# A change to a kernel

A Trainium2 kernel in raw Bass. Each change is traced through the code before it is run; then its result is given, and at the end why.

## The inputs

From the reference program:

~~~python
D_MODEL = 2048
BATCH = 1
SEQ = 512
DEPTH = 2
DEC_BATCH = 8
DEC_SEQ = 8
PAST_LEN = 1024
PAGE_SIZE = 128
N_A_LAYERS = DEPTH // 2
N_B_LAYERS = DEPTH - N_A_LAYERS
D_CONV = D_MODEL
CONV_WIDTH = 3
N_HEADS = 16
Q_LORA_RANK = 512
KV_LORA_RANK = 512
QK_NOPE_DIM = 128
QK_ROPE_DIM = 64
V_HEAD_DIM = 128
D_ATTN = N_HEADS * V_HEAD_DIM
SOFTMAX_SCALE = (QK_NOPE_DIM + QK_ROPE_DIM) ** -0.5
ROPE_THETA = 10000.0
RMS_EPS = 1e-6
Q_BLOCK = 128
kernel_name = "yoco_shortconv_mla_step"
_drawn_inputs = setup_inputs
def setup_inputs(seed: int = 0) -> dict:
    key = jax.random.key(seed)
    ks = jax.random.split(key, 26)
    f32 = jnp.float32
    n_pages = PAST_LEN // PAGE_SIZE
    n_used = DEC_BATCH * n_pages
    n_pool = n_used + max(1, n_used // 4)
    nrm = lambda k, shape, s: jax.random.normal(k, shape, f32) * s
    page_table = jax.random.permutation(ks[0], n_pool)[:n_used].reshape(DEC_BATCH, n_pages).astype(jnp.int32)
    return {
        'x_prompt': nrm(ks[1], (BATCH, SEQ, D_MODEL), 1.0),
        'x_sample': nrm(ks[2], (DEC_BATCH, DEC_SEQ, D_MODEL), 1.0),
        'state_conv': nrm(ks[3], (N_A_LAYERS, DEC_BATCH, CONV_WIDTH - 1, D_CONV), 1.0),
        'cache_ckv': nrm(ks[4], (n_pool, PAGE_SIZE, KV_LORA_RANK), 1.0),
        'cache_kpe': nrm(ks[5], (n_pool, PAGE_SIZE, QK_ROPE_DIM), 1.0),
        'page_table': page_table,
        'c_prompt': nrm(ks[6], (BATCH, D_MODEL), 1.0),
        'c_sample': nrm(ks[7], (DEC_BATCH, D_MODEL), 1.0),
        'w_ada': nrm(ks[8], (DEPTH, D_MODEL, 3 * D_MODEL), 0.5 * D_MODEL ** -0.5),
        'b_ada': nrm(ks[9], (DEPTH, 3 * D_MODEL), 0.02),
        'g_pre': 1.0 + nrm(ks[10], (DEPTH, D_MODEL), 0.02),
        'g_post': 1.0 + nrm(ks[11], (DEPTH, D_MODEL), 0.02),
        'conv_w_in': nrm(ks[12], (N_A_LAYERS, D_MODEL, 4 * D_CONV), D_MODEL ** -0.5),
        'conv_w': nrm(ks[13], (N_A_LAYERS, CONV_WIDTH, D_CONV), CONV_WIDTH ** -0.5),
        'conv_w_out': nrm(ks[14], (N_A_LAYERS, D_CONV, D_MODEL), D_CONV ** -0.5),
        'kv_g_in': 1.0 + nrm(ks[15], (D_MODEL,), 0.02),
        'kv_w_down': nrm(ks[16], (D_MODEL, KV_LORA_RANK + QK_ROPE_DIM), D_MODEL ** -0.5),
        'kv_g_latent': 1.0 + nrm(ks[17], (KV_LORA_RANK,), 0.02),
        'kv_w_up': nrm(ks[18], (KV_LORA_RANK, N_HEADS, QK_NOPE_DIM + V_HEAD_DIM), KV_LORA_RANK ** -0.5),
        'mla_w_in': nrm(ks[19], (N_B_LAYERS, D_MODEL, Q_LORA_RANK + D_ATTN), D_MODEL ** -0.5),
        'mla_g_q': 1.0 + nrm(ks[20], (N_B_LAYERS, Q_LORA_RANK), 0.02),
        'mla_w_uq': nrm(ks[21], (N_B_LAYERS, Q_LORA_RANK, N_HEADS * (QK_NOPE_DIM + QK_ROPE_DIM)), Q_LORA_RANK ** -0.5),
        'mla_w_out': nrm(ks[22], (N_B_LAYERS, D_ATTN, D_MODEL), D_ATTN ** -0.5),
    }
def setup_inputs(seed=0):
    import zlib
    import numpy as np
    out = dict(_drawn_inputs(seed))
    spreads = {}
    factors = {'g_post': 7.071, 'kv_g_in': 2.749, 'kv_g_latent': 2.977, 'mla_g_q': 8.0}
    for name, (base, spread) in spreads.items():
        noise = np.random.default_rng([zlib.crc32(name.encode()), seed]).standard_normal(out[name].shape)
        drawn = base * np.exp(spread * noise) if base else spread * noise
        out[name] = __import__('jax').numpy.asarray(drawn.astype(out[name].dtype))
    for name, factor in factors.items():
        out[name] = (out[name] * factor).astype(out[name].dtype)
    return out
~~~

## The kernel

This version passes the check below. Parts that the changes do not touch are left out, as marked.

~~~python
from contextlib import ExitStack
import numpy as np
import concourse.bass as bass
from concourse import mybir
F32 = mybir.dt.float32
F32R = mybir.dt.float32r
I32 = mybir.dt.int32
ALU = mybir.AluOpType
ACT = mybir.ActivationFunctionType
AX = mybir.AxisListType
P = 128
D = 2048
KT = D // P
TP = 512
NB, NS = 8, 8
TS = NB * NS
T = TP + TS
HALF = T // 2
H = 16
R = 512
# ... lines 21 to 23 left out
PAST, PAGE = 1024, 128
NPG = PAST // PAGE
POOL_PAGES = 80
BEGUN = 1
# ... lines 28 to 33 left out
CH = 1024
CH3 = 2 * 3 * P
CH2 = 2 * 2 * P
HK = KT // 2
PROD = 7
# ... lines 39 to 41 left out
NM = NB + 1
# ... lines 43 to 49 left out
PAIRS = KT // 2
W_PAIR = W_PLAIN + 4
W_KV = W_PAIR + PROD * (PAIRS - 1)
S_KV = W_PRE + 4 * (UNITS + PAIRS)
RAW_TURNS = W_PRE // 2 + UNITS + 2 + PAIRS - 1
PART_TURNS = 16 * (W_PRE // 2)
A21_TURNS = 16 * (FIRST8 // 8)
W_MLA = W_KV + W_THREE + 2 + 1
# ... lines 58 to 61 left out
W_GRP = W_MLA + 2 * (CT + H) + H // G
W_OUT = W_GRP + 6 * (H // G)
W_PAIR2 = W_OUT + 4
S_PAIRS = (W_PRE + 4 * UNITS, W_OUT + S_KV - W_KV)
RAW_BEFORE = [[W_PRE // 2 + UNITS + 2] * 2,
              [RAW_TURNS + len([c for c in range(W_KV, W_PAIR2) if c % 2 == s]) for s in range(2)]]
NEWP = NS // 2
PGC = PAGE + NEWP
PGT = (CT + 1) * PGC
PGW = PGT + R
_C = {}
_n = 0
for _name, _w in (("bada", 96), ("gpre", 2 * KT), ("gpost", 2 * KT), ("gin", KT), ("glat", CT), ("gq", CT),
                  ("cw", 3 * KT), ("c", KT * 32), ("state", KT * NB * 2), ("ident", P), ("ones", P),
# ... lines 76 to 80 left out
class Chunk:
    def __init__(self, c, k=0, i=None):
        self.c, self.k, self.i = c, k, i
    def __add__(self, d):
        return Chunk(self.c + d, self.k, self.i)
    def at(self, d=0):
        return self.c + d if self.i is None else self.i * self.k + (self.c + d)
    @property
    def slot(self):
        return self.c % 2
    def turns(self):
        first = self.c // 2 + 1 if self.c < W_PRE else (self.c - W_KV) // 2 + (RAW_TURNS + 1)
        return first if self.i is None else self.i * (self.k // 2) + first
    def src(self):
        return self.at() if self.c < W_PRE else self.at(S_KV - W_KV)
def build(nc, wstream, adastream, x_in, small_in, cos_in, sin_in, pages, ptab, wk_in, wv_in,
          y_out, cst_out, ckv_out, kpe_out, rope_park, y_park):
    with ExitStack() as ctx:
# ... lines 99 to 123 left out
        NAT_ODD = at("page_latent_odd", xo, [P, NPG, R])
        PGB = at("page_t_end", xo + 4608, [P, 2, PGT])
# ... lines 126 to 130 left out
        BH, BL = (at(f"b12_{n}", xo + i * HK * HALF, [P, HK, HALF], F32R) for i, n in enumerate(("hi", "lo")))
# ... lines 132 to 135 left out
        OH = at("operand_hi", po, [P, KT * T], F32R)
        OL = at("operand_lo", po + KT * T, [P, KT * T], F32R)
# ... lines 138 to 143 left out
        QLAT = at("q_lat", po + 14336, [P, CT, NB, P])
        QPS = at("q_rope_sample", po + 12544, [ROPE, NB, H, NS])
        PGA = at("page_t", po, [P, 6, PGT])
        OLS = at("sample_out_latent", po + 4096, [P, R])
        CKN = [at(f"new_latent_{n}", po + 4608 + i * R, [TS, R], F32R) for i, n in enumerate(("hi", "lo"))]
        NAT = at("page_latent", po + 5760, [P, NPG, R])
        NAT_LO = [at("page_latent_lo", po + 5760, [P, NPG, R], F32R), at("page_latent_odd_lo", xo, [P, NPG, R], F32R)]
# ... lines 151 to 161 left out
        PGA_ODD = [at("page_t_odd0", ao, [P, 3, PGT]), at("page_t_odd1", xo + 4608 + 2 * PGT, [P, 3, PGT])]
        PGB_ODD = at("page_t_end_odd", ao + 3 * PGT + 4, [P, 2, PGT])
# ... lines 164 to 174 left out
        PTB = at("page_ids", place(NB * NPG), [1, NB * NPG], I32)
        ro = place(T)
        PTS = [at(f"probs_t_sample_{n}", o, [P, NPG * P], F32R) for n, o in (("hi", po + 9856), ("lo", ro))]
        PTN = [at(f"probs_t_new_{n}", o, [TS, P], F32R) for n, o in (("hi", po + 10880), ("lo", ro + NPG * P))]
        R0 = at("rstd0", ro, [P, T])
        uo = place(TP + 8 + NB * (NS + 2))
        UP = at("u_prompt", uo, [P, TP + 2])
        US = at("u_sample", uo + TP + 8, [P, NB, NS + 2])
# ... lines 183 to 185 left out
        HI_AT = (xo + 4612 + 5 * PGT, xo + 4612 + 5 * PGT + R, xo + 4096, po + 11648, po + 13568, mo,
# ... lines 187 to 193 left out
        PRN = at("probs_new", to + PAST, [P, TS])
# ... lines 195 to 204 left out
        ADA_THIRD = at("ada_third", po + 4 * T, [P, 4, T])[:, :, HALF:HALF + 2 * P]
# ... lines 206 to 213 left out
        QPE_EARLY = at("q_rope_sample_early", xo + 2304, [ROPE, NB, H, NS])
# ... lines 215 to 217 left out
        def small(name, lo=0, n=None):
            o, w = _C[name]
            return SM[:, o + lo:o + (w if n is None else lo + n)]
# ... lines 221 to 227 left out
        def wait(eng, s, value):
            if not isinstance(value, int) or value > 0:
                eng.wait_ge(s, value)
# ... lines 231 to 239 left out
        def pair_operand(y, q, idx):
            return Chunk((W_PAIR, W_PAIR2)[y] + PROD * (q - 1) + idx)
        def pair_unit(y, q):
            n = UNITS - 1 + q + y * (PAIRS - 1)
            return n, (q + 1) % 2, n - 2 if q > 1 else UNITS - 1 + y * (PAIRS - 1)
        def pair_raw(y, q, slot):
            return 16 * (RAW_BEFORE[y][slot] + q)
        def pairs_parked(y, q):
            return 32 * (KT - 1) + 64 * (PAIRS * y + q)
        def part_block(t, kh, a, lo=0, n=HK):
            return t[:, :].rearrange("p (k a n) -> p k a n", a=2, n=HALF)[:, HK * kh + lo:HK * kh + lo + n, a, :]
        def rope_chunk(g):
            return Chunk(W_MIX + 5 * g + 4)
        def toks(ap):
            return ap.rearrange("p (b t) -> p b t", b=NB)
# ... lines 255 to 257 left out
        tables_landed = sem("tables_landed")
# ... lines 259 to 292 left out
        qlat_done, qlat_evac = sem("qlat_done"), sem("qlat_evac")
        score_done, bias_ready, exp_done, p_ready = sem("score_done"), sem("bias_ready"), sem("exp_done"), sem("p_ready")
        tr_done, pt_evac, pv_done, o_done = (sem(n) for n in ("tr_done", "pt_evac", "pv_done", "o_done"))
        nat_hi, nat_split = sem("nat_hi"), sem("nat_split")
        pgt_landed, end_landed, nat_landed = ([sem(f"{n}_landed{i}") for i in range(2)] for n in ("pgt", "end", "nat"))
        sq_ready, sqk_done, new_done, new_evac = sem("sq_ready"), sem("sqk_done"), sem("new_done"), sem("new_evac")
        s_bias, s_exp, s_norm = sem("s_bias"), sem("s_exp"), sem("s_norm")
        str_done, spt_v, spt_a, spv_done, ols_ready, olt_done, olt_evac = (
            sem(n) for n in ("str_done", "spt_v", "spt_a", "spv_done", "ols_ready", "olt_done", "olt_evac"))
        wv_landed = [sem(f"wv_landed{i}") for i in range(G)]
        so_done, so_evac = sem("so_done"), sem("so_evac")
        o_hi, o_ready = sem("o_hi"), sem("o_ready")
        wo = {k: [sem(f"wo_{k}{i}") for i in range(2)] for k in ("sq", "sq_used", "evac", "scaled")}
        normed, out_normed, yout_ready, y_added = sem("normed"), sem("out_normed"), sem("yout_ready"), sem("y_added")
# ... lines 307 to 312 stand in the diff
                if n.i is not None or n.c >= 2:
                    sp.wait_ge(w_lo_ready, n.at(-1))
                src = wstream[bass.ds(n.src(), 1), :, 0:width].rearrange("a p n -> p (a n)")
                sp.dma_start(WR[:, n.slot, 0:width], src).then_inc(raw_landed[n.slot], 16)
            def load_ada(blk, j, dst, landed):
                src = adastream[bass.ds(blk, 1), bass.ds(j, 1), :, :].rearrange("a b p n -> p (a b n)")
                sp.dma_start(dst, src).then_inc(landed, 16)
            sp.dma_start(SM[:, :], small_in).then_inc(small_landed, 16)
            for q in range(4):
                w = KT * T // 4
                sp.dma_start(X[:, q * w:(q + 1) * w], x_in[:, q * w:(q + 1) * w]).then_inc(x_landed[q], 16)
            sp.dma_start(PTB[:, :], ptab).then_inc(tables_landed, 16)
            def load_part(unit, part, dst, landed):
                sp.dma_start(dst, wstream[bass.ds(unit * 4 + (W_PRE + part), 1), :, :].rearrange("a p n -> p (a n)")).then_inc(landed, 16)
            load_w(Chunk(0), CH2)
            load_w(Chunk(1), CH2)
            for i in range(ADA0):
# ... lines 330 to 335 left out
                if 1 <= i < W_PRE - 1:
                    load_w(Chunk(i + 1), CH2)
# ... lines 338 to 343 left out
            for part, dst, landed in ((0, RA11, raw_landed[0]), (1, RA12, raw_landed[1])):
                sp.wait_ge(w_lo_ready, W_PRE - 1 + part)
                load_part(0, part, dst, landed)
            def load_mod(m, j):
                sp.wait_ge(ada_used, m * 8 + (8 * ADA0 - 2 + (j if j > 2 else (1, 2, 0)[j])))
                blk = m * 2 + (2 * ADA0 + j // 4)
                src = adastream[bass.ds(blk, 1), bass.ds(j % 4, 1), :, :].rearrange("a b p n -> p (a b n)")
                dst = ADA6[j % 3][:, :]
                if j % 3 == 2:
                    if isinstance(m, int) and m == 0:
                        sp.wait_ge(w_used, W_PRE)
                    src, dst = src.rearrange("p (k n) -> p k n", k=4), ADA_THIRD
                sp.dma_start(dst, src).then_inc(ada_landed[j % 3], 16)
            def park_y(m):
                sp.wait_ge(gate_done, m + 1)
                for a in range(2):
                    sp.dma_start(y_park[:, bass.ds(m * T + a * HALF, HALF)], Y[a][:, :]).then_inc(y_parked, 16)
# ... lines 361 to 383 left out
            with sp.Fori(1, KT - 1) as m:
# ... lines 385 to 408 left out
            sp.dma_start(COS[:, :], cos_in).then_inc(tables_landed, 16)
            sp.dma_start(SIN[:, :], sin_in).then_inc(tables_landed, 16)
            sp.wait_ge(gate_done, KT)
            sp.dma_start(cst_out, CST[:, :]).then_inc(stored, 16)
            def load_pair(y, q, part, dst, landed):
                sp.dma_start(dst, wstream[S_PAIRS[y] + 4 * q + part, :, :]).then_inc(landed, 16)
            def park_pair(y, q):
                v = pair_unit(y, q)[1]
                for j in range(2):
                    sp.wait_ge((co, wo)[y]["scaled"][j], q + 1)
                    for a, src in enumerate(((C11, C12), (C21, C22))[j]):
                        c = (2 * q + j) * T + a * HALF
                        sp.dma_start(y_park[:, c:c + HALF], src[v][:, :]).then_inc(y_parked, 16)
# ... lines 422 to 427 left out
            def pair_loads(y, q):
                n = pair_unit(y, q)[0]
                if q < PAIRS - 1:
# ... lines 431 to 435 left out
                    load_pair(y, q + 1, 2, RA21[:, :], a21_landed)
                    sp.wait_ge(w_lo_ready, pair_operand(y, q, 5).at(1))
                    load_pair(y, q + 1, 1, RA12, raw_landed[1])
                    park_pair(y, q - 1)
                    sp.wait_ge(w_lo_ready, pair_operand(y, q, 6).at(1))
                    load_pair(y, q + 1, 3, RA22[:, :], a22_landed)
            for q in range(1, PAIRS):
                pair_loads(0, q)
            for g, idx in enumerate((1, 2)):
                sp.wait_ge(w_used, pair_operand(0, PAIRS - 1, idx).at(1))
# ... lines 446 to 457 stand in the diff
            x_back(3)
            b1_back(12, 14)
            park_pair(0, PAIRS - 1)
            sp.wait_ge(y_parked, pairs_parked(0, PAIRS))
            b1_back(14, 16)
            for n in range(W_KV + 2, W_MLA + 2):
                load_w(Chunk(n))
                if n == W_MLA:
                    sp.wait_ge(x1_ready, KT)
                    sp.dma_start(y_out, X[:, :]).then_inc(x_parked, 16)
# ... lines 468 to 471 left out
            with sp.Fori(0, (W_MIX - W_MLA) // 2) as i:
                for k in range(2):
                    load_w(Chunk(W_MLA + 2 + k, 2, i))
            for g in range(H // G):
                for k in range(5):
                    load_w(Chunk(W_MIX + 2 + 5 * g + k))
                    if g and k == 2:
                        park_rope(g - 1)
            for n in range(W_REST + 2, W_REST + 5):
                load_w(Chunk(n))
# ... lines 482 to 486 left out
            for n in range(W_REST + 5, W_GRP + 2):
                load_w(Chunk(n))
            def load_wk(h, s):
                sp.dma_start(WK[s][:, :], wk_in[bass.ds(h, 1), :, :].rearrange("a p n -> p (a n)")).then_inc(wk_landed[s], 16)
            def load_rope(g, turns, s):
                sp.wait_ge(rope_parked[s], 64 * turns)
                for kind in range(4):
                    src = rope_park[kind, bass.ds(g, 1), :, :].rearrange("a (j r) n -> r (a j) n", j=G)
                    sp.dma_start(QPE[RH * kind:RH * kind + RH, :].bitcast(F32).rearrange("p (j n) -> p j n", j=G), src).then_inc(qpe_landed, 16)
            sp.wait_ge(w_used, W_GRP)
            load_rope(0, 1, 0)
# ... lines 498 to 518 stand in the diff
                if last:
                    sp.wait_ge(tables_landed, 48)
                    sp.wait_ge(w_used, W_OUT)
                    load_keys(0, 0)
                else:
                    sp.wait_ge(score_done, g * 16 + 16)
                    sp.wait_ge(rope_parked[1], 128)
                    load_rope(g + 1, 2, 0)
                for j in range(0 if last else G):
                    sp.wait_ge(qlat_done, g * G + (j + 1))
                    load_wk(g * G + (j + G), j)
            with sp.Fori(0, H // G - 1) as g:
# ... lines 531 to 544 stand in the diff
            for s in range(G):
                load_wv(s, s)
            with sp.Fori(1, H // G) as i:
                for s in range(G):
                    sp.wait_ge(so_done, i * G + (s + 1 - G))
                    load_wv(i * G + s, s)
            sp.wait_ge(olt_evac, NB + BEGUN)
            load_pair(1, 1, 2, RA21[:, :], a21_landed)
            load_pair(1, 1, 3, RS1[:, :], a21_landed)
            load_pair(1, 1, 3, RA22[:, :], a22_landed)
            load_w(Chunk(W_OUT + 2))
            load_w(Chunk(W_OUT + 3))
            sp.wait_ge(w_lo_ready, W_OUT + 3)
            load_pair(1, 1, 1, RA12, raw_landed[1])
            sp.wait_ge(w_lo_ready, W_OUT + 4)
            load_pair(1, 1, 0, RA11, raw_landed[0])
            for q in range(1, PAIRS):
                pair_loads(1, q)
            sp.wait_ge(y_parked, pairs_parked(1, PAIRS - 2))
            sp.dma_start(YA[:, :], y_park[:, 8 * T:11 * T]).then_inc(x_landed[2], 16)
            sp.dma_start(YM[:, :], y_park[:, 11 * T:12 * T]).then_inc(x_landed[2], 16)
            for g, idx in enumerate((1, 2)):
                sp.wait_ge(w_used, pair_operand(1, PAIRS - 1, idx).at(1))
                sp.dma_start(X1_ODD[:, 4 * g:4 * g + 4, :], tile_pairs(y_out)[:, 4 * g:4 * g + 4, 1, :]).then_inc(x_landed[g], 16)
            sp.wait_ge(w_used, pair_operand(1, PAIRS - 1, 4).at(1))
# ... lines 570 to 576 left out
            sp.wait_ge(stored, 16 * (2 + KT // 2))
            sp.wait_ge(y_added, 16 * (KT // 2))
        @block.gpsimd
        def _(pool):
            def rest(n, width=CH):
                pool.wait_ge(w_hi_ready, n.at(1))
                pool.tensor_tensor(WL[:, n.slot, 0:width], WR[:, n.slot, 0:width], WH[:, n.slot, 0:width].bitcast(F32),
                                   ALU.subtract).then_inc(w_lo_ready, 1)
            with pool.Fori(0, W_PRE // 2) as i:
                rest(Chunk(0, 2, i), CH2)
                rest(Chunk(1, 2, i), CH2)
            pool.wait_ge(w_lo_ready, W_KV + 2)
            assert (W_PAIR2 - W_KV) % 2
            with pool.Fori(0, (W_PAIR2 - W_KV) // 2 - 1) as i:
# ... lines 591 to 596 stand in the diff
                pool.wait_ge(out_normed, 2 * n + 1)
                pool.dma_start(y_out[:, c], B1[:, c], accum_op=ALU.add).then_inc(y_added, 16)
        @block.tensor
        def _(pe):
            def tile(n, p, ready=None, each=None, hi=OH, lo=OL, kts=KT, cols=P, split=2):
                per = kts // split
                last = None
                for q in range(split):
                    c = n + q
                    pe.wait_ge(w_hi_ready, c.at(1))
                    for kk in range(per):
                        k = q * per + kk
# ... lines 609 to 612 left out
                        for a in range(2):
                            for x in (hi, lo):
                                pe.matmul(PS[0:cols, 2 * p + a, 0:HALF], WH[:, c.slot, kk * cols:(kk + 1) * cols],
                                          x[:, k * T + a * HALF:k * T + (a + 1) * HALF],
                                          start=(k == 0 and x is hi), stop=False)
                    pe.wait_ge(w_lo_ready, c.at(1))
                    for kk in range(per):
                        k = q * per + kk
                        for a in range(2):
                            last = pe.matmul(PS[0:cols, 2 * p + a, 0:HALF], WL[:, c.slot, kk * cols:(kk + 1) * cols],
                                             hi[:, k * T + a * HALF:k * T + (a + 1) * HALF],
                                             start=False, stop=(k == kts - 1))
                    last.then_inc(w_used, 1)
            def three_tiles(n, i, ready, each=None):
                for w in (WH, WL):
                    pe.wait_ge(w_hi_ready if w is WH else w_lo_ready, n.at(1))
                    for kk in range(2):
                        k = 2 * i + kk
                        if w is WH:
# ... lines 632 to 634 left out
                        for t in range(3):
                            for a in range(2):
                                for x in (OH, OL) if w is WH else (OH,):
                                    last = pe.matmul(PS[:, 2 * t + a, 0:HALF], w[:, n.slot, (3 * kk + t) * P:(3 * kk + t + 1) * P],
                                                     x[:, k * T + a * HALF:k * T + (a + 1) * HALF],
                                                     start=(w is WH and k == 0 and x is OH),
                                                     stop=(w is WL and k == KT - 1))
# ... lines 642 to 652 left out
            def two_tiles(n, i):
                for w in (WH, WL):
                    pe.wait_ge(w_hi_ready if w is WH else w_lo_ready, n.at(1))
                    for kk in range(2):
                        k = 2 * i + kk
                        if w is WH:
                            pe.wait_ge(h_ready, k + 1)
                        for t in range(2):
                            for a in range(2):
                                bank = 2 * t + a if t + a < 2 else 7
                                for x in (OH, OL) if w is WH else (OH,):
                                    last = pe.matmul(PS[:, bank, 0:HALF], w[:, n.slot, (2 * kk + t) * P:(2 * kk + t + 1) * P],
                                                     x[:, k * T + a * HALF:k * T + (a + 1) * HALF],
                                                     start=(w is WH and k == 0 and x is OH),
                                                     stop=(w is WL and k == KT - 1))
                last.then_inc(w_used, 1)
            def product(c, hi, lo, bank, first, last):
                pe.wait_ge(w_hi_ready, c.at(1))
                for k in range(HK):
                    for x in (hi, lo):
                        pe.matmul(PS[:, bank, 0:HALF], WH[:, c.slot, k * P:(k + 1) * P], x(k),
                                  start=(first and k == 0 and x is hi), stop=False, skip_group_check=True)
                pe.wait_ge(w_lo_ready, c.at(1))
                for k in range(HK):
                    done = pe.matmul(PS[:, bank, 0:HALF], WL[:, c.slot, k * P:(k + 1) * P], hi(k),
# ... lines 678 to 728 left out
            def column_sums(added, n):
                for s in added:
                    pe.wait_ge(s, n + BEGUN)
# ... lines 732 to 735 left out
            def column_rstd(added, n, use):
                for s in added:
                    pe.wait_ge(s, n + BEGUN)
                for b, o in (*enumerate(TOKENS[3:], 3), *enumerate(TOKENS[:3])):
                    if b == 0:
                        pe.wait_ge(added[1], n + 1 + BEGUN)
# ... lines 742 to 748 left out
            def add_squares(ready, used, k, n, before=0):
# ... lines 750 to 753 left out
                last.then_inc(used[k % 2] if k < n - 1 else stat_done, 1)
            pe.sem_inc(pv_done, BEGUN)
# ... lines 756 to 773 left out
            with pe.Fori(1, KT - 1) as m:
                conv_units(m)
            unit(KT - 1, 0, [(0, 1, 2), (), (), (3, 4, 5), (), (), (6, 7)])
            def plain_part(c, banks, blocks, first, split, ready):
                pe.wait_ge(w_hi_ready, c.at(1))
                for (hi, lo), bank, halves_ready in zip(blocks, banks, ready):
                    for k in range(HK):
                        if k % (HK // 2) == 0:
                            pe.wait_ge(split, halves_ready[k // (HK // 2)])
                        for x in (hi, lo):
                            pe.matmul(PS[:, bank, 0:HALF], WH[:, c.slot, k * P:(k + 1) * P], x(k),
                                      start=(first and k == 0 and x is hi), stop=False, skip_group_check=True)
                pe.wait_ge(w_lo_ready, c.at(1))
                for (hi, lo), bank in zip(blocks, banks):
                    for k in range(HK):
                        last = pe.matmul(PS[:, bank, 0:HALF], WL[:, c.slot, k * P:(k + 1) * P], hi(k),
# ... lines 790 to 806 left out
            def pair_products(y, q):
# ... lines 808 to 812 left out
                elif q == 2:
                    for j in range(2):
                        pe.wait_ge((co, wo)[y]["evac"][j], 1 + BEGUN)
                else:
                    pe.wait_ge((co, wo)[y]["evac"][0], q - 1 + BEGUN)
# ... lines 818 to 838 left out
            for q in range(1, PAIRS):
                pair_products(0, q)
            column_rstd(co["sq_used"], PAIRS, 1)
            pe.wait_ge(part_evac, evacuated(UNITS - 2 + PAIRS, "c21"))
            for j in range(2):
                pe.wait_ge(co["evac"][j], KT // 2 + BEGUN)
            for i in range(W_THREE):
                three_tiles(Chunk(W_KV + i), i, xg_ready, each=lambda k: add_squares(xsq_ready, xsq_used, k, KT, KT // 2))
            pe.wait_ge(var_ready, 2)
            tile(Chunk(W_KV + W_THREE), 3)
            pe.wait_ge(kv_evac, 3)
            n = Chunk(W_KV + W_THREE + 2)
            pe.wait_ge(w_hi_ready, n.at(1))
            pe.wait_ge(w_lo_ready, n.at(1))
            for k in range(KT):
                for a in range(2):
                    for w, x in ((WH, OH), (WH, OL), (WL, OH)):
                        last = pe.matmul(PS[0:ROPE, 4 + a, 0:HALF], w[:, n.slot, k * ROPE:(k + 1) * ROPE],
                                         x[:, k * T + a * HALF:k * T + (a + 1) * HALF],
                                         start=(k == 0 and w is WH and x is OH), stop=(k == KT - 1 and w is WL))
                last.then_inc(xg_read if k < KT - 1 else w_used, 1)
            for i in range(CT // 2):
                for j in range(2):
                    pe.wait_ge(qa_evac[j], i + BEGUN)
# ... lines 863 to 865 left out
            def gate_tiles(i, n):
                for j in range(2):
                    pe.wait_ge(z1_evac[j], i + BEGUN)
                    tile(n + 2 * j, j)
            for j in range(2):
                pe.wait_ge(qa_evac[j], CT // 2 + BEGUN)
# ... lines 872 to 875 left out
            def rope_tiles(g, n):
# ... lines 877 to 879 left out
                for w in (WH, WL):
                    if w is WL:
                        pe.wait_ge(w_lo_ready, n.at(1))
                    for k in range(CT):
                        for p in range(2):
                            for a in range(2):
                                for x in (QNH, QNL) if w is WH else (QNH,):
                                    last = pe.matmul(PS[:, 4 + 2 * p + a, 0:HALF],
                                                     w[:, n.slot, k * 256 + p * P:k * 256 + (p + 1) * P],
                                                     x[:, k * T + a * HALF:k * T + (a + 1) * HALF],
                                                     start=(w is WH and k == 0 and x is QNH),
                                                     stop=(w is WL and k == CT - 1))
# ... lines 892 to 898 left out
            for j in range(2):
                pe.wait_ge(z1_evac[j], H // 2 + BEGUN)
            pe.wait_ge(rope_evac, H // G)
            with pe.Fori(0, H // G) as g:
                n = Chunk(W_GRP, 6, g)
                def key_tiles(nn, c):
                    pe.wait_ge(w_hi_ready, nn.at(1))
                    for w in (WH, WL):
                        if w is WL:
                            pe.wait_ge(w_lo_ready, nn.at(1))
                        for jj in range(2):
                            for k in range(CT):
                                for x in (CKH, CKL) if w is WH else (CKH,):
                                    last = pe.matmul(PS[:, 2 * c + jj, :], w[:, nn.slot, k * 256 + jj * P:k * 256 + (jj + 1) * P],
                                                     x[:, k * TP:(k + 1) * TP], start=(w is WH and k == 0 and x is CKH),
                                                     stop=(w is WL and k == CT - 1))
                    last.then_inc(w_used, 1)
                def value_tiles(nn, c):
                    pe.wait_ge(w_hi_ready, nn.at(1))
                    for w in (WH, WL):
                        if w is WL:
# ... lines 920 to 944 left out
                def sample_queries(j):
# ... lines 946 to 950 left out
                    last.then_inc(qlat_done, 1)
# ... lines 952 to 981 left out
                def values(j):
                    pe.wait_ge(o_done, g * G + (j + BEGUN))
# ... lines 984 to 991 left out
                    last.then_inc(pv_done, 1)
                pe.wait_ge(qlat_evac, g * G + BEGUN)
                query_tiles(n, 0)
                pe.wait_ge(o_done, g * G + BEGUN)
# ... lines 996 to 1024 left out
            def sample_scores(b, odd, turns):
# ... lines 1026 to 1031 left out
                for form, released in ((triple, 1), (single, 0)):
                    if form is single:
                        pe.wait_ge(sq_ready, b * 2 + 2)
                    for c in range(2):
                        if form is triple and c == 0:
                            pe.wait_ge(pgt_landed[odd], turns * 96 + 96)
# ... lines 1038 to 1051 left out
            def sample_values(b, odd):
# ... lines 1053 to 1055 left out
                pe.wait_ge(olt_evac, b + BEGUN)
                for j in range(NPG):
                    pe.wait_ge(nat_split, b * NPG + (j + 1))
# ... lines 1059 to 1064 left out
                last.then_inc(spv_done, 1)
# ... lines 1066 to 1070 left out
            pe.wait_ge(qlat_evac, H + BEGUN)
            pe.wait_ge(o_done, H + BEGUN)
# ... lines 1073 to 1087 left out
            pe.wait_ge(olt_evac, NB + BEGUN)
# ... lines 1089 to 1102 left out
        def _(act):
# ... lines 1104 to 1115 left out
            for s in (*co["evac"], *wo["evac"], *qa_evac, *z1_evac):
                act.sem_inc(s, BEGUN)
# ... lines 1118 to 1126 left out
            def split_high(kh, a, h, done):
                lo = h * (HK // 2)
                dst = part_block(OH, kh, a, lo, HK // 2) if (kh, a) != (0, 1) else BH[:, lo:lo + HK // 2, :]
                act.activation(dst, part_block(B1, kh, a, lo, HK // 2), ACT.Copy).then_inc(done, 1)
# ... lines 1131 to 1144 left out
            def mixed_hi(kind, kh, a, raw, lo=0, n=HK):
                act.wait_ge(t_raw, raw)
                act.activation(TH[:, kind, lo:lo + n, :], blocks(kh, a, lo, n), ACT.Copy).then_inc(t_hi, 1)
# ... lines 1148 to 1232 left out
            def pair_square(y, q, j, a):
                n = pair_unit(y, q)[0]
                if q == 0:
                    act.wait_ge(w_used, (W_PLAIN, W_OUT)[y] + 3 + j)
# ... lines 1237 to 1241 left out
                act.wait_ge((co, wo)[y]["sq_used"][j], q + BEGUN)
                return act.activation(SQ[j][:, a * HALF:(a + 1) * HALF], pair_sources(y, q)[j][a], ACT.Square)
            def pair_scale(y, q, j):
                v = pair_unit(y, q)[1]
                src, dst = pair_sources(y, q)[j], ((C11, C12), (C21, C22))[j]
# ... lines 1247 to 1252 left out
                act.wait_ge((co, wo)[y]["sq"][j], q + 1 + (q == PAIRS - 1 and j))
# ... lines 1254 to 1340 left out
            for t in range(CT):
                act.wait_ge(kv_evac, t + 1)
                if t >= 2:
                    act.wait_ge(kv_sq_used, t - 1 + BEGUN)
                act.activation(TT[t % 2][:, :], CKV[:, t * T:(t + 1) * T], ACT.Square).then_inc(kv_sq, 1)
            act.wait_ge(x_parked, 16)
            for i in range(CT // 2):
                n = Chunk(W_MLA + 2 + 4 * i)
                for j in range(2):
                    round_w(n + 2 * j)
                    round_w(n + (2 * j + 1))
                    if i == 0:
                        act.wait_ge(kv_sq_used, CT - 1 + j + BEGUN)
                    act.wait_ge(qa_sq_used[j], i + BEGUN)
# ... lines 1355 to 1358 left out
            def gate_tiles(i, n, between=None):
                for j in range(2):
# ... lines 1361 to 1364 left out
                    dst = B1[:, i * (2 * T) + j * T:i * (2 * T) + (j + 1) * T]
                    act.activation(halves(dst), pair(j), ACT.Silu).then_inc(z1_evac[j], 1)
# ... lines 1367 to 1442 left out
            def sample_out(b):
                act.wait_ge(s_norm, b + 1)
                act.wait_ge(spv_done, b + 1)
                act.activation(OLS[:, :], PS[:, 7, :], ACT.Copy, scale=MX[:, 12:13]).then_inc(ols_ready, 1)
            def latents_high(odd, turns):
                act.wait_ge(nat_landed[odd], turns * (16 * NPG) + 16 * NPG)
                for j in range(NPG):
                    act.activation(NAT_HI[j][:, :], (NAT_ODD if odd else NAT)[:, j, :], ACT.Copy).then_inc(nat_hi, 1)
# ... lines 1451 to 1463 left out
            act.wait_ge(olt_done, NB)
# ... lines 1465 to 1479 left out
        def _(dve):
            steps = [0, None]
            def step(ins):
# ... lines 1483 to 1486 left out
                else:
                    i, per, first = steps[1]
                    dve.wait_ge(dve_step, (i - first) * per + steps[0] if first else i * per + steps[0])
# ... lines 1490 to 1520 left out
            def modulate(tile, k, shift, raw, prompt=True):
# ... lines 1522 to 1526 left out
                dve.tensor_tensor(s, s, MOD[:, shift + k, 1:NM].unsqueeze(2).broadcast_to([P, NB, NS]), ALU.add).then_inc(raw, 1)
            def rest(k, hi_done, n, ready):
                dve.wait_ge(hi_done, n)
                c = slice(k * T, (k + 1) * T)
                dve.tensor_tensor(OL[:, c], B1[:, c], OH[:, c].bitcast(F32), ALU.subtract).then_inc(ready, 1)
            for s in (*co["sq_used"], *wo["sq_used"], *qa_sq_used, kv_sq_used, qlat_evac, o_done, olt_evac):
                dve.sem_inc(s, BEGUN)
# ... lines 1534 to 1537 left out
            def mix(out, x, y, lo, n):
                dve.tensor_tensor(blocks(X, *out, lo, n), blocks(X, *x, lo, n), blocks(X, *y, lo, n), ALU.subtract).then_inc(t_raw, 1)
                raws[0] += 1
                dve.wait_ge(t_raw, raws[0])
            def mix_rest(lo, whole=True):
                dve.wait_ge(h_ready, lo + HK + HK // 2)
# ... lines 1544 to 1547 left out
            def mixed_lo(kind, kh, a, hi, raw, lo, n=HK // 2):
                dve.wait_ge(t_hi, hi)
                dve.wait_ge(t_raw, raw)
                dve.tensor_tensor(TL[:, HK * kh + lo:HK * kh + lo + n, a, :], blocks(X, kh, a, lo, n),
                                  TH[:, kind, lo:lo + n, :].bitcast(F32), ALU.subtract).then_inc(t_lo, 1)
# ... lines 1553 to 1643 left out
            def split_low(kh, a, h, rounded, done):
                dve.wait_ge(*rounded)
                lo = h * (HK // 2)
                hi, dst = ((part_block(t, kh, a, lo, HK // 2) for t in (OH, OL)) if (kh, a) != (0, 1)
                           else (t[:, lo:lo + HK // 2, :] for t in (BH, BL)))
                dve.tensor_tensor(dst, part_block(B1, kh, a, lo, HK // 2), hi.bitcast(F32), ALU.subtract).then_inc(done, 1)
# ... lines 1650 to 1744 left out
            def mixed_out(kind, kh, a, hi, raw):
                dve.wait_ge(t_hi, hi)
# ... lines 1747 to 1762 left out
            def pair_add(y, q, j):
                dve.wait_ge((co, wo)[y]["sq"][j], q + 1)
                dve.tensor_tensor(ACC[:, :], ACC[:, :], SQ[j][:, :], ALU.add).then_inc((co, wo)[y]["sq_used"][j], 1)
                dve.wait_ge((co, wo)[y]["sq_used"][j], q + 1 + BEGUN)
# ... lines 1767 to 1771 left out
            def pair_samples(y, q, j):
                dve.wait_ge((co, wo)[y]["evac"][j], q + 1 + BEGUN)
                b = toks((C12, C22)[j][pair_unit(y, q)[1]][:, TP - HALF:HALF])
                dve.tensor_tensor(b, b, AT[:, 2 * q + j, 1:NM].unsqueeze(2).broadcast_to([P, NB, NS]), ALU.mult).then_inc((co, wo)[y]["scaled"][j], 1)
# ... lines 1776 to 1844 left out
            def rest_xg(t):
                if t:
                    c = slice((t - 1) * T, t * T)
                    dve.wait_ge(xg_hi, t)
                    if t == 3:
                        dve.wait_ge(y_parked, pairs_parked(0, PAIRS))
# ... lines 1851 to 1860 left out
            def latent_square(t):
                dve.wait_ge(kv_sq, t + 1)
                dve.tensor_tensor(ACC[:, :], ACC[:, :], TT[t % 2][:, :], ALU.add).then_inc(kv_sq_used, 1)
                dve.wait_ge(kv_sq_used, t + 1 + BEGUN)
            dve.wait_ge(w_used, W_KV + W_THREE)
# ... lines 1866 to 1885 left out
            dve.wait_ge(tables_landed, 48)
# ... lines 1887 to 1901 left out
            def qa_squares(i):
                for j in range(2):
                    dve.wait_ge(qa_sq[j], i + 1)
                    dve.tensor_tensor(ACC[:, :], ACC[:, :], TT[j][:, :], ALU.add).then_inc(qa_sq_used[j], 1)
                    dve.wait_ge(qa_sq_used[j], i + 1 + BEGUN)
            loop(0, CT // 2, 0, qa_squares)
            rstd(4, R, 5)
            for j in range(2):
                dve.wait_ge(qa_evac[j], CT // 2 + BEGUN)
# ... lines 1911 to 1951 left out
            def group(g):
# ... lines 1953 to 1968 left out
                def out(j):
                    dve.wait_ge(pv_done, g * G + (j + 1 + BEGUN))
                    o = B1[:, bass.ds(g * (G * T) + j * T, TP)]
                    dve.tensor_tensor(o, PS[:, 7, :], o, ALU.mult).then_inc(o_done, 1)
                def sample_query(j):
                    dve.wait_ge(qlat_done, g * G + (j + 1))
                    dst = QLAT[:, :, :, bass.ds(g * (G * NS) + j * NS, NS)]
                    src = PS[:, j, :].rearrange("p (k n) -> p k n", k=CT)[:, :, TS:P]
                    copy(dst, src.rearrange("p k (b t) -> p k b t", b=NB)).then_inc(qlat_evac, 1)
# ... lines 1978 to 1996 left out
            for j in range(2):
                dve.wait_ge(z1_evac[j], H // 2 + BEGUN)
# ... lines 1999 to 2005 left out
            def sample_new(b, odd, turns):
                dve.wait_ge(end_landed[odd], turns * 32 + 32)
# ... lines 2008 to 2026 left out
            def sample_probs(b, first):
# ... lines 2028 to 2037 left out
                used = PRN[:, bass.ds(b * NS, NS)]
# ... lines 2039 to 2042 left out
            def latents_low(b, odd, pages):
                for j in pages:
                    dve.wait_ge(nat_hi, b * NPG + (j + 1))
# ... lines 2046 to 2106 left out
            for t in range(KT):
# ... lines 2108 to 2113 left out
                else:
                    dve.wait_ge(wo["evac"][t % 2], t // 2 + 1 + BEGUN)
# ... lines 2116 to 2123 left out
def kernel(x_prompt, x_sample, state_conv, cache_ckv, cache_kpe, page_table, c_prompt, c_sample,
# ... lines 2125 to 2155 left out
    before = W_MIX - W_MLA
# ... lines 2157 to 2192 left out
    pages = np.concatenate([keys.reshape(POOL_PAGES, P, PGT), cache_ckv], axis=2)
# ... lines 2194 to 2215 left out
~~~

## The check

Each version is built for the chip and then run in the instruction-level simulator with its race detector on. The run must end, and the outputs must be finite and agree with the reference within bounds. A version can fail by a data race, a semaphore race, a deadlock, NaN or inf, wrong values, a read of memory that it has not written, or a refusal by the build. The simulator fills memory that was never written with NaN and refuses most reads of bytes that still belong to an earlier tile. The race detector takes semaphore waits and drains, with what follows from them, as order. Queue order serves between TensorE's matmuls and transposes, except in the row-tile case below; on another engine it does not order a compute instruction's write after an earlier compute instruction's read, whatever the distance. It also counts as data races, when nothing orders them, two engines on one PSUM bank and 32-partition quadrant, reads included; two matmuls from different row tiles of one tiling mode into one bank and quadrant; and two Pool instructions in which different Q7 cores both read or both write the same 16 partitions, the cores being counted from each operand's start partition. A wait on an engine's compute instruction covers its earlier compute instructions. Most reads of SBUF or PSUM bytes last written under another tensor's name are refused, padding included.

## Change 1, to the kernel above

~~~diff
--- before.py
+++ after.py
@@ -307,6 +307,13 @@
         dve_step = sem("dve_step")
         stored = sem("stored")
         block = ctx.enter_context(nc.Block())
+        def load_pages(eng, b, dst, lo, hi, landed, used, per=0):
+            for j in range(NPG):
+                page = dst(j)
+                pid = eng.value_load(PTB[0:1, bass.ds(b * NPG + j, 1)], min_val=0, max_val=POOL_PAGES - 1)
+                if j % 3 == 0 and used is not None and (j == 0 or per):
+                    eng.wait_ge(used[0], used[1] + j // 3 * per)
+                eng.dma_start(page, pages[bass.ds(pid, 1), :, lo:hi].rearrange("a p n -> p (a n)")).then_inc(landed[j // 6 % len(landed)], 16)
         @block.sync
         def _(sp):
             def load_w(n, width=CH):
@@ -446,12 +453,12 @@
                 x_back(g)
             sp.wait_ge(w_used, pair_operand(0, PAIRS - 1, 4).at(1))
             sp.wait_ge(y_parked, pairs_parked(0, PAIRS - 2))
+            load_w(Chunk(W_KV))
             b1_back(0, 4)
+            park_pair(0, PAIRS - 2)
+            load_w(Chunk(W_KV + 1))
             b1_back(4, 8)
             x_back(2)
-            load_w(Chunk(W_KV))
-            park_pair(0, PAIRS - 2)
-            load_w(Chunk(W_KV + 1))
             sp.wait_ge(w_used, pair_operand(0, PAIRS - 1, 6).at(1))
             sp.wait_ge(y_parked, pairs_parked(0, PAIRS - 1))
             b1_back(8, 12)
@@ -498,21 +505,12 @@
             sp.wait_ge(rope_evac, H // G)
             for j in range(G):
                 load_wk(j, j)
-            def load_pages(b, dst, lo, hi, landed, used, per=0):
-                for j in range(NPG):
-                    page = dst(j)
-                    pid = sp.value_load(PTB[0:1, bass.ds(b * NPG + j, 1)], min_val=0, max_val=POOL_PAGES - 1)
-                    if j % 3 == 0 and used is not None and (j == 0 or per):
-                        sp.wait_ge(used[0], used[1] + j // 3 * per)
-                    sp.dma_start(page, pages[bass.ds(pid, 1), :, lo:hi].rearrange("a p n -> p (a n)")).then_inc(landed[j // 6 % len(landed)], 16)
             def load_keys(b, odd, used=None):
                 def place_of(j):
                     if j >= 6:
                         return (PGB_ODD if odd else PGB)[:, j - 6, :]
                     return PGA_ODD[j // 3][:, j % 3, :] if odd else PGA[:, j, :]
-                load_pages(b, place_of, 0, PGT, (pgt_landed[odd], end_landed[odd]), used, 1)
-            def load_latents(b, odd, used=None):
-                load_pages(b, lambda j: (NAT_ODD if odd else NAT)[:, j, :], PGT, PGW, nat_landed[odd:odd + 1], used)
+                load_pages(sp, b, place_of, 0, PGT, (pgt_landed[odd], end_landed[odd]), used, 1)
             def group_loads(g, n, last):
                 for k in range(6):
                     load_w(n + k)
@@ -531,14 +529,10 @@
                 group_loads(g, Chunk(W_GRP + 2, 6, g), False)
             group_loads(H // G - 1, Chunk(W_GRP + 2 + 6 * (H // G - 1)), True)
             sp.wait_ge(qlat_done, H)
-            load_latents(0, 0)
             load_keys(1, 1)
-            sp.wait_ge(pv_done, H + BEGUN)
-            load_latents(1, 1)
             with sp.Fori(0, NB // 2 - 1) as i:
                 for odd in range(2):
                     load_keys(i * 2 + (2 + odd), odd, (sqk_done, i * 6 + (1 + 3 * odd)))
-                    load_latents(i * 2 + (2 + odd), odd, (spv_done, i * 2 + (1 + odd)))
             def load_wv(h, s):
                 sp.dma_start(WV[:, s, :], wv_in[bass.ds(h, 1), :, :].rearrange("a p n -> p (a n)")).then_inc(wv_landed[s], 16)
             sp.wait_ge(sqk_done, NB * 3)
@@ -591,6 +585,16 @@
                 rest(Chunk(W_KV + 2, 2, i))
                 rest(Chunk(W_KV + 3, 2, i))
             rest(Chunk(W_PAIR2 - 1))
+            def load_latents(b, odd, used=None):
+                load_pages(pool, b, lambda j: (NAT_ODD if odd else NAT)[:, j, :], PGT, PGW, nat_landed[odd:odd + 1], used)
+            pool.wait_ge(tables_landed, 48)
+            pool.wait_ge(qlat_done, H)
+            load_latents(0, 0)
+            pool.wait_ge(pv_done, H + BEGUN)
+            load_latents(1, 1)
+            with pool.Fori(0, NB // 2 - 1) as i:
+                for odd in range(2):
+                    load_latents(i * 2 + (2 + odd), odd, (spv_done, i * 2 + (1 + odd)))
             pool.wait_ge(x_parked, 16)
             for n in range(KT // 2):
                 c = slice(2 * n * T, (2 * n + 1) * T)
~~~

### Trace

1. Hunks in order.
- Hunk A: `load_pages` moves to block level and takes `eng`. It touches PTB, `pages`, the `landed` list and the `used` pair.
- Hunk B (SP): `load_w(Chunk(W_KV))` moves ahead of `b1_back(0, 4)`. `park_pair(0, PAIRS - 2)` and `load_w(Chunk(W_KV + 1))` move ahead of `b1_back(4, 8)` and `x_back(2)`. It touches WR slots, `raw_landed`, `y_parked`, `y_park`, B1 and X.
- Hunk C (SP): the local `load_pages` goes, and `load_keys` passes `sp`. `load_latents` is removed here.
- Hunk D (SP): the calls `load_latents(0, 0)`, `load_latents(1, 1)` and the looped one go, with the wait `pv_done, H + BEGUN`. `load_keys` stays.
- Hunk E (Pool): after `rest(Chunk(W_PAIR2 - 1))` come waits on `tables_landed` 48 and `qlat_done` H, then all latent loads into NAT / NAT_ODD with `nat_landed`, then the old `x_parked` tail.

2. Hunk A, legality. `eng.value_load(PTB[0:1, ...])` reads an int32 SBUF word, and PTB is filled by `sp.dma_start(PTB[:, :], ptab).then_inc(tables_landed, 16)`. COS and SIN add 32 more to the same semaphore, so 48 is the full count and Pool's wait covers PTB. The copy is F32 from DRAM to an F32 tile, with no cast and no PSUM operand. The Trainium skill's DMA page permits plain copies from the GpSimd queue (SWDGE). For latents `landed` is a one-entry list, so `j // 6 % 1` = 0 and eight pages give 128, which matches `turns * (16 * NPG) + 16 * NPG`. For keys, j 0..5 gives 96 on `pgt_landed` and j 6..7 gives 32 on `end_landed`, matching `turns * 96 + 96` and `turns * 32 + 32`. The counts close.

3. Hunk B, WR reuse. `load_w` waits `w_lo_ready >= n.at(-1)`. For W_KV that is W_KV-1, so every chunk through W_KV-2 is split. W_KV = W_PAIR + 7*7, so W_KV-2 is `pair_operand(0, 7, 5)`. For W_KV+1 the wait is W_KV, so chunk idx 6 is split. Each load carries its own guard wherever it stands. The wait on idx 4 of `w_used` and the wait `y_parked, pairs_parked(0, PAIRS - 2)` still precede all of them.

4. Hunk B, can the new order block? `park_pair(0, 6)` waits `scaled[j] >= 7`, and W_KV+1 waits for idx 6 of pair 7 to be split. Would either need `b1_back(4, 8)` or `x_back(2)`, now issued later? The printed `product` and `pair_scale` lines do not read returned B1 columns. The printed part of `pair_samples` names only `evac`, C12/C22, AT and its increment of `scaled`. The bodies of `b1_back`, `x_back` and parts of `pair_products` are left out, so only the printed lines support this. The loads that move later see more waits before them, not fewer. `pairs_parked(0, PAIRS - 1)` is still waited after `park_pair(0, 6)`, by the line before `b1_back(8, 12)`. No fault shows here.

5. Hunk E, what must Pool finish before its first latent load? Pool's instructions stand in one program, so the waits inside `rest` come first. Let N = W_PAIR2 - W_KV, odd by `assert (W_PAIR2 - W_KV) % 2`. The loop makes N//2 - 1 trips of two chunks.
- Trip 0: W_KV+2 and W_KV+3.
- A middle trip i: W_KV+2+2i and W_KV+3+2i.
- Last trip, i = N//2 - 2: the second chunk is W_KV+3+N-1-4 = W_KV+N-2 = W_PAIR2-2.

Then comes `rest(Chunk(W_PAIR2 - 1))`. Since `W_PAIR2 = W_OUT + 4`, the last two are W_OUT+2 and W_OUT+3. Each begins with `pool.wait_ge(w_hi_ready, n.at(1))`, that is W_OUT+3 and W_OUT+4.

6. Who brings chunks W_OUT+2 and W_OUT+3 in? The group loads run `load_w(n + k)` for k 0..5 with n = W_GRP+2+6g. For the last g = H//G - 1 the highest chunk is W_GRP+2+6(H//G)-6+5 = W_GRP + 6(H//G) + 1 = W_OUT+1. The next ones are printed on SP as:
`sp.wait_ge(olt_evac, NB + BEGUN)` ... `load_w(Chunk(W_OUT + 2))`, `load_w(Chunk(W_OUT + 3))`.
So raw chunk W_OUT+2 is requested only after `olt_evac` reaches 8+1 = 9.

7. Could `w_hi_ready` reach W_OUT+3 without that load? ACT's `round_w` body is left out. Its place is the rounding of WR into WH, the raw bytes being announced by `raw_landed`, which `load_w` increments. Chunk W_OUT+2's increment comes from the blocked load. The passing kernel's Pool rests WR minus WH for that chunk, so the rounded data must be that chunk's. No other printed load supplies it.

8. What does `olt_evac` = 9 need? DVE starts it at BEGUN = 1 through `dve.sem_inc(s, BEGUN)`, so eight evacuations remain, one per sample sequence. Backwards through the printed lines:
- The evacuations follow `olt_done`, the transposes of OLS. OLS is written by `sample_out(b)`, which waits `spv_done, b + 1`.
- `spv_done` comes from `sample_values(b, odd)`, which waits `nat_split, b * NPG + (j + 1)`.
- `nat_split` comes from `latents_low`, which waits `nat_hi, b * NPG + (j + 1)`.
- `nat_hi` comes from `latents_high`, which waits `nat_landed[odd] >= 128`.
- `nat_landed` is now incremented only by Pool's `load_latents`.

For b = 0, `nat_landed[0]` stays 0 until Pool passes step 5.

9. Close the loop. Pool sits at `w_hi_ready >= W_OUT+3`. That needs SP's `load_w(Chunk(W_OUT + 2))`, and SP waits there or earlier for the sample attention. The sample attention needs `nat_landed[0] >= 128` from Pool, behind that same wait. In the old code SP itself issued the latents before waiting for `olt_evac`, so the cycle did not exist. No timing removes it, because every link is a semaphore wait or program order on one engine. SP may even stop before `olt_evac`: `load_keys(i * 2 + ...)` and `sp.wait_ge(sqk_done, NB * 3)` come earlier.

10. Remaining places. `load_keys(1, 1)` formerly followed `load_latents(0, 0)` on SP without waiting for it, so losing it takes no wait from `load_keys(1, 1)`. The removed SP wait on `pv_done` also stood before the looped `load_keys`. Those carry `used` = (`sqk_done`, 1 + ...), and sample scores follow `pe.wait_ge(o_done, H + BEGUN)` in the printed PE code, which is later than `pv_done`. Whether WV or another buffer loaded later lay behind the removed latent waits is in part in hidden lines, and Pool's stop comes first in any case.

11. Weighing. Hunks A to D show no certain fault ahead of the sample phase. The Pool placement gives a cycle on every schedule: the Pool rest of W_OUT+2, then SP's load behind `olt_evac` 9, then the sample values, then `nat_landed`, then Pool again. The forecast is that the simulator stops with Pool, SP, ACT, DVE and PE all waiting.

Verdict before the run: it deadlocks (chance of passing: 2 in 100).

### Result

The version deadlocked.

~~~text
DeadlockException: Deadlock detected!
simulate(): machine quiescent with 60 timeline(s) still parked — deadlock:
  core 0 I-12928: parked on SemWait { wait: SyncWait { sync_type: semaphore, id: 218, ant_name: Some("nat_landed0"), wait_mode: sem_ge_imm, wait_value: Some(128), wait_reg: None }, receive_overhead_ns: 8 }
  core 0 I-15218: parked on SemWait { wait: SyncWait { sync_type: semaphore, id: 212, ant_name: Some("nat_hi"), wait_mode: sem_ge_imm, wait_value: Some(1), wait_reg: None }, receive_overhead_ns: 7 }
[cut]
~~~

## Trying a fix

Step 9 found this cycle: `nat_landed0` at 128 is ACT's wait for page latents, `nat_hi` at 1 is DVE's behind it. Pool must issue latents between `rest` of W_OUT+1, the last chunk loaded before the sample phase, and `rest` of W_OUT+2.

~~~diff
--- before.py
+++ after.py
@@ -582,8 +582,8 @@
             pool.wait_ge(w_lo_ready, W_KV + 2)
             assert (W_PAIR2 - W_KV) % 2
-            with pool.Fori(0, (W_PAIR2 - W_KV) // 2 - 1) as i:
+            with pool.Fori(0, (W_PAIR2 - W_KV) // 2 - 2) as i:
                 rest(Chunk(W_KV + 2, 2, i))
                 rest(Chunk(W_KV + 3, 2, i))
-            rest(Chunk(W_PAIR2 - 1))
+            rest(Chunk(W_OUT + 1))
             def load_latents(b, odd, used=None):
                 load_pages(pool, b, lambda j: (NAT_ODD if odd else NAT)[:, j, :], PGT, PGW, nat_landed[odd:odd + 1], used)
@@ -596,4 +596,6 @@
                 for odd in range(2):
                     load_latents(i * 2 + (2 + odd), odd, (spv_done, i * 2 + (1 + odd)))
+            rest(Chunk(W_OUT + 2))
+            rest(Chunk(W_OUT + 3))
             pool.wait_ge(x_parked, 16)
             for n in range(KT // 2):
~~~

One trip fewer ends the loop at W_OUT; W_OUT+1, W_OUT+2 and W_OUT+3 follow singly, so each chunk is split once. The last latent load needs `spv_done` 6, before `olt_evac` 9. The risks are that ACT's left-out code rounds W_OUT or W_OUT+1 only after its latent waits, or that Pool lacks an order which SP had over the bytes of NAT or NAT_ODD. Its printed two-ahead rounding speaks against the first. Chance of passing: 80 in 100.

The patched version passed the check.

The pass confirms the cycle and shows that the order W_OUT + 1, latents, W_OUT + 2 does not deadlock. The cycle asks only that the latents stand ahead of `rest` of W_OUT + 2. No printed line requires them to stand after `rest` of W_OUT + 1, so the "must" before the patch is too strict at that end. The printed messages show ACT's and DVE's waits, and Pool's own wait is not among them. It also shows that the risks named in the forecast, ACT's left-out rounding order and the order over NAT and NAT_ODD, did no harm in the simulator; the patched version was not run on a chip. The fault is cured with no wait added. Nothing of the change is given up, since both moved `rest` calls need chunks loaded after `olt_evac` 9.

## Why change 1 failed

A load moved to another engine inherits every wait ahead of it in that engine's program, so none of those waits may depend on the data it brings. This follows from program order and the printed waits. Before the change SP issued the latents itself, ahead of its own `olt_evac` wait.

A chip would hang too (not run): the cycle is semaphore waits and program order, which the Trainium skill's page "Debugging Trainium Hangs" names as an unsatisfiable set of dependencies or semaphore waits.

The trace in hindsight. Steps 5, 6, 8 and 9 decided it, and they hold. Recounted: pair operand 5 for W_KV - 2, `scaled` 7, 128 per latent set, and 96 and 32 for keys all hold. Step 8 speaks of printed lines, but the increments of `nat_split`, `olt_done` and `olt_evac` stand in left-out lines. Step 7 rested on the left-out body of `round_w`; step 4 on the bodies of `b1_back`, `x_back` and part of `pair_products`; step 10 on the left-out calls of `sample_scores`. The patched version keeps the SP reordering and the Pool-issued page loads, and its pass settles in the simulator the doubts of steps 4 and 10.

To carry over. When loads move to another engine's program, list the waits already ahead of them there and follow each to its producer; here one producer waited for data that the moved loads bring.
